# A change to a kernel

A Trainium2 kernel in raw Bass. Each change is traced through the code before it is run; then its result is given, and at the end why.

## The inputs

From the reference program:

~~~python
D_MODEL = 1024
BATCH = 1
SEQ = 128
DEPTH = 2
DEC_BATCH = 1
DEC_SEQ = 128
PAST_LEN = 128
GRID_W = 64
HEAD_DIM = 64
W_GROUP = D_MODEL // 4
H_GDN = W_GROUP // HEAD_DIM
H_RET = W_GROUP // HEAD_DIM
H_NAT = W_GROUP // HEAD_DIM
SC_WIDTH = W_GROUP
GDN_CONV = 3
SC_CONV = 3
CHUNK = 64
WIN_ROWS = 8
WIN_COLS = 16
QBLOCK = 128
ROPE_BASE = 10000.0
N_GROUPS = 4
EXPERTS_PER_GROUP = 8
N_EXPERTS = N_GROUPS * EXPERTS_PER_GROUP
TOP_K = 2
EXPERT_FF = 256
EPS = 1e-6
IN_SIZES = (3 * W_GROUP, W_GROUP, 2 * H_GDN, 2 * H_GDN, 3 * W_GROUP, W_GROUP, 3 * W_GROUP, 3 * SC_WIDTH)
IN_WIDTH = 3 * W_GROUP + W_GROUP + 4 * H_GDN + 4 * W_GROUP + 3 * W_GROUP + 3 * SC_WIDTH
kernel_name = 'hybrid_diffusion_parallel_heads_step'
~~~

The reference program's inputs, by name, type and shape:

~~~text
x_prompt: float32 [1, 128, 1024]
x_sample: float32 [1, 128, 1024]
state_gdn: float32 [1, 2, 2, 4, 64, 64]
state_ret: float32 [1, 2, 2, 4, 64, 64]
cache_nat_k: float32 [1, 2, 128, 4, 64]
cache_nat_v: float32 [1, 2, 128, 4, 64]
c: float32 [1, 1024]
c_ctx: float32 [1024]
ada_w: float32 [2, 1024, 6144]
ada_b: float32 [2, 6144]
norm_mix_w: float32 [2, 1024]
norm_ffn_w: float32 [2, 1024]
w_in: float32 [2, 1024, 3600]
gdn_conv_w: float32 [2, 3, 768]
gdn_a_log: float32 [2, 2, 4]
gdn_dt_bias: float32 [2, 2, 4]
gdn_norm_w: float32 [2, 64]
ret_gamma_logit: float32 [2, 2, 4]
nat_q_norm_w: float32 [2, 64]
nat_k_norm_w: float32 [2, 64]
nat_rpb: float32 [2, 4, 15, 31]
sc_conv_w: float32 [2, 3, 256]
w_out: float32 [2, 1024, 1024]
router_group_w: float32 [2, 1024, 4]
router_group_b: float32 [2, 4]
router_expert_w: float32 [2, 1024, 32]
router_expert_b: float32 [2, 32]
moe_w_gate: float32 [2, 32, 1024, 256]
moe_w_up: float32 [2, 32, 1024, 256]
moe_w_down: float32 [2, 32, 256, 1024]
~~~

## The kernel

This version passes the check below. Parts that the changes do not touch are left out, as marked.

~~~python
import math
from contextlib import ExitStack
import numpy as np
import concourse.bass as bass
from concourse import mybir
F32 = mybir.dt.float32
I32 = mybir.dt.int32
F32R = mybir.dt.float32r
ACT = mybir.ActivationFunctionType
ALU = mybir.AluOpType
AX = mybir.AxisListType
P = 128
D_MODEL, DEPTH = 1024, 2
KT = D_MODEL // P
NS = 2
TOK = NS * P
HEADS, HD = 4, 64
GRID_W, WIN_ROWS, WIN_COLS = 64, 8, 16
N_GROUPS, PER_GROUP, FF = 4, 8, 256
N_EXPERTS = N_GROUPS * PER_GROUP
ROUTER = N_GROUPS + N_EXPERTS
EPS = 1e-6
BIG = 1e30
QK_SCALE = HD ** -0.5
LEVELS = 7
RING, SLOT = 4, 6144
ADA_SLOTS, IN_SLOTS, OUT_SLOTS = 8, 5, 3
HEAD_SLOTS = ADA_SLOTS + IN_SLOTS + OUT_SLOTS
ADA_TILES = 6
ADA_FIRST = 3
ADA_UNITS = ADA_TILES * KT
def ada_piece(s, level):
    own = ADA_FIRST + (2 if s == 0 else 4)
    if level < 0:
        return own, 0, 2 * ADA_UNITS // 3
    if level == 0:
        return own, 2 * ADA_UNITS // 3, ADA_UNITS // 3
    if s == 0:
        return ADA_FIRST + 3, (level - 1) * (ADA_UNITS // 6), ADA_UNITS // 6
    return None, 0, 0
def ada_load(i):
    return i if i < ADA_FIRST else i + IN_SLOTS
def in_load(i):
    return ADA_FIRST + i
def out_load(i):
    return ADA_SLOTS + IN_SLOTS + i
TOKCOLS = 16 + 2 * HEADS * HD
OUT_TILES = (4, 2, 2)
assert HEAD_SLOTS % RING == 0 and N_EXPERTS % RING == 0
def layout(*parts):
    at, out = 0, {}
    for name, width in parts:
        out[name] = slice(at, at + width)
        at += width
    return out, at
CONST, CONST_W = layout(
# ... lines 57 to 60 left out
PARAM, PARAM_W = layout(
# ... lines 62 to 65 left out
ARENA, ARENA_W = layout(
# ... lines 67 to 69 left out
GROUP_W = 8 * 512
PER = dict(
# ... lines 72 to 87 left out
    route_oh=1, ht_mm=4, rank_mm=1, flag=1,
    ht_hi=4, ht_lo=4, sel=1, ga_mm=8, ga_hi=8, ga_lo=8, cg_mm=1, cg_dve=1, st_mm=2, st_act=2,
    half_mm=32, gu_mm=32, tr_mm=32, hi_a=31, hi_b=31, lo_a=31, lo_b=31, g_silu=32, g_act=32, act_t=32, yg_hi=4, yg_lo=5,
    scatter_mm=4,
)
def build_trunk(nc, src, dst):
    with ExitStack() as ctx:
        def sb(name, *shape):
            return ctx.enter_context(nc.sbuf_tensor(name, list(shape), F32))
        def two_types(name, *shape):
            with nc.sbuf_tensor(name, list(shape), F32) as plain:
                pass
            rounded = ctx.enter_context(nc.sbuf_tensor(name + "_r", list(shape), F32R))
            return plain, rounded
# ... lines 102 to 131 left out
        most = ctx.enter_context(nc.sbuf_tensor("most", [P, 1], I32))
        ps = ctx.enter_context(nc.psum_tensor("ps", [P, 8, 512], F32))
        sem = {name: ctx.enter_context(nc.semaphore(name)) for name in PER}
        slot_in = [ctx.enter_context(nc.semaphore(f"slot_in{j}")) for j in range(RING)]
        const_in = ctx.enter_context(nc.semaphore("const_in"))
        cond_in = ctx.enter_context(nc.semaphore("cond_in"))
        cond_zero = ctx.enter_context(nc.semaphore("cond_zero"))
        cond_e = ctx.enter_context(nc.semaphore("cond_silu"))
        state_out = ctx.enter_context(nc.semaphore("state_out"))
        kv_out = ctx.enter_context(nc.semaphore("kv_out"))
        y_out = ctx.enter_context(nc.semaphore("y_out"))
        chain_dve = ctx.enter_context(nc.semaphore("chain_dve"))
        chain_act = ctx.enter_context(nc.semaphore("chain_act"))
        def C(name):
            return const[:, CONST[name]]
        def Q(name):
            return param[:, PARAM[name]]
        def A(name):
            return arena[:, ARENA[name]]
        def bc(ap, *shape):
            return ap.broadcast_to([P, *shape])
# ... lines 153 to 169 left out
        def group(g, part):
            at = g0 + g * GROUP_W + part * 512
            return arena[:, at:at + 512].rearrange("p (h c) -> p h c", h=HEADS)
# ... lines 173 to 189 left out
        def three(ap):
            return ap.rearrange("p (k c) -> p k c", k=KT)
        def halves(ap):
            return ap.rearrange("p (b n) -> p b n", b=2)
# ... lines 194 to 200 left out
        assert after_w + 1600 <= ARENA_W
        ht_hi = param_r[:, PARAM["ck"].start:PARAM["ck"].start + 2048].rearrange("p (s n) -> p s n", s=2)
        ht_lo = h_lo.rearrange("p k t -> p (k t)").rearrange("p (s n) -> p s n", s=2)
        norm2 = arena[:, 0:2048]
# ... lines 205 to 213 left out
        after = [C("after_f"), C("after_b")]
# ... lines 215 to 218 left out
        def bank(b, width=512):
            return ps[:, b, 0:width]
        def heads(ap):
            return ap.rearrange("p (h c) -> p h c", h=HEADS)
        def unit_slot(v):
            return 1 + v // 3, slice(v % 3 * 2 * P, (v % 3 + 1) * 2 * P)
        def tiles768(ap, cols):
            return ap.rearrange("p (k n) -> p k n", k=KT)[:, :, cols]
        def proj_bank(u):
            return (u + 2) % 8
        block = ctx.enter_context(nc.Block())
        def rise(layer, name, n):
            return layer * PER[name] + n
        class Links:
            def __init__(self):
                self.count = 0
            def next(self):
                self.count += 1
                return self.count
            def restart(self):
                self.count = 0
        @block.sync
        def _(sp):
            sp.dma_start(condT[:], src["condT"]).then_inc(cond_in, 16)
            def ring_in(n, what):
                rows, width = what
                sp.dma_start(ring[n % RING][:, 0:width], rows).then_inc(slot_in[n % RING], 16)
# ... lines 246 to 253 left out
            def head_slot(l, i):
                name, part, width, _, _ = loads[i]
                if name == "w_tok":
                    return src[name][l], width
                if name == "w_out":
                    return src[name][l][:, part:part + width], width
                return src[name][l, part], width
            def slot_free(l, i):
                if i < HEAD_SLOTS:
                    _, _, _, name, n = loads[i]
                    sp.wait_ge(sem[name], rise(l, name, n))
                else:
                    sp.wait_ge(sem["down_mm"], rise(l, "down_mm", i - HEAD_SLOTS + 1))
            for l in range(DEPTH):
# ... lines 268 to 281 left out
                for e in range(RING):
                    slot_free(l, HEAD_SLOTS - RING + e)
                    ring_in(e, (src["moe"][l, e], SLOT))
                with sp.Fori(1, N_EXPERTS // RING) as turn:
                    e4 = turn * RING
                    for j in range(RING):
# ... lines 288 to 294 left out
        def _(pe):
            mm = nc.tensor.matmul
            def in_slot(l, i):
                pe.wait_ge(slot_in[i % RING], l * (16 * (HEAD_SLOTS + N_EXPERTS) // RING) + 16 * (i // RING + 1))
            with pe.Fori(0, DEPTH) as l:
                pe.wait_ge(cond_e, 1)
                pe.wait_ge(sem["layer_done"], rise(l, "layer_done", 1))
                def ada(i, bank_in, units=range(ADA_UNITS)):
                    if units[0] == 0:
                        in_slot(l, ada_load(i))
                    slot = ring[ada_load(i) % RING][:]
                    for u in units:
                        m, k = divmod(u, KT)
                        lead = 2 * (ADA_TILES - 1 - m)
                        j = 32 * (k % 4)
                        last = mm(ps[j:j + 32, bank_in, 0:P], condp[:, k, lead:lead + 32], slot[:, k * 768 + m * P:k * 768 + (m + 1) * P],
                                  start=u < 4, stop=u >= ADA_UNITS - 4, tile_position=(0, j), skip_group_check=True)
                    if units[-1] == ADA_UNITS - 1:
                        last.then_inc(sem["ada_mm"], 1)
                def ada_transpose(i, bank_out):
                    pe.wait_ge(const_in, 32)
                    pe.wait_ge(sem["ada_row"], rise(l, "ada_row", i + 1))
                    mm(ps[:, bank_out, 0:2 * ADA_TILES], adarow, C("fold"),
                       start=True, stop=True).then_inc(sem["ada_tr"], 1)
# ... lines 319 to 328 left out
                def norm_sum(squares, part, bank_in, tiles):
                    pe.wait_ge(sem["norm_sq"], rise(l, "norm_sq", part))
                    for k in tiles:
                        last = mm(bank(bank_in, TOK), C("ones"), squares[:, k * TOK:(k + 1) * TOK], start=k == 0, stop=k == KT - 1)
                    if tiles[-1] == KT - 1:
                        last.then_inc(sem["norm_mm"], 1)
# ... lines 335 to 593 left out
                        last.then_inc(sem["ht_mm"], 1)
# ... lines 595 to 600 left out
                mm(ps[:, 1, 8:12], C("ones"), oh4[:, 1], start=False, stop=True).then_inc(sem["rank_mm"], 1)
                pe.wait_ge(const_in, 32)
                pe.wait_ge(sem["flag"], rise(l, "flag", 1))
                def split_products(out, slot_lo, at, x_hi, x_lo, start, stop):
                    hi, lo = w_hi[:, at:at + P], slot_lo[:, at:at + P]
                    mm(out, hi, x_hi, start=start, stop=False, skip_group_check=True)
                    mm(out, hi, x_lo, start=False, stop=False, skip_group_check=True)
                    return mm(out, lo, x_hi, start=False, stop=stop, skip_group_check=True)
                def first_products(e, j, which, name):
                    slot_lo = ring_r[j][:]
                    for fblk in range(2):
                        for k in range(KT):
                            last = split_products(ps[:, 4 + 2 * (j % 2) + which, fblk * TOK:(fblk + 1) * TOK], slot_lo,
                                                  which * 2048 + k * FF + fblk * P, h_hi[:, k, :], h_lo[:, k, :],
                                                  k == 0, k == KT - 1)
                    last.then_inc(sem[name], 1)
                def down(e, j, final):
                    slot_lo = ring_r[j][:]
                    for f8 in range(KT):
                        for kk in range(2):
                            last = split_products(ps[:, f8 // 2, (f8 % 2) * TOK:(f8 % 2 + 1) * TOK], slot_lo,
                                                  4096 + kk * D_MODEL + f8 * P, gated_hi[:, j % 2, kk, :], sg_lo[:, j % 2, kk, :],
                                                  False, final and f8 % 2 == 1 and kk == 1)
                    last.then_inc(sem["down_mm"], 1)
                def step(e, j, first=1, last=False):
                    nxt = (j + 1) % RING
                    if not last:
                        pe.wait_ge(sem["lo_gate"], rise(l, "lo_gate", e + 2))
                        if first > 0:
                            pe.wait_ge(sem["silu"], rise(l, "silu", e))
                        first_products(e + 1, nxt, 0, "gate_mm")
                        pe.wait_ge(sem["lo_up"], rise(l, "lo_up", e + 2))
                        if first > 0:
                            pe.wait_ge(sem["prod"], rise(l, "prod", e))
                        first_products(e + 1, nxt, 1, "up_mm")
                    if first >= 0:
                        pe.wait_ge(sem["lo_down"], rise(l, "lo_down", e + 1))
                        pe.wait_ge(sem["act_lo"], rise(l, "act_lo", e + 1))
                        down(e, j, last)
                def gate_up(e, j, group, first_half):
                    hi = w_hi[:, 0:4096].rearrange("p (w k n) -> p k w n", w=2, k=KT)
                    lo = ring_r[j][:, 0:4096].rearrange("p (w k n) -> p k w n", w=2, k=KT)
                    out = bank((j % 2)).rearrange("p (w n) -> p w n", w=2)
                    for k in range(0, 4) if first_half else range(4, KT):
                        x_hi, x_lo = hg_hi[:, k, group:group + P], hg_lo[:, k, group:group + P]
                        mm(out, x_hi, hi[:, k], start=k == 0, stop=False)
                        mm(out, x_lo, hi[:, k], start=False, stop=False)
                        last = mm(out, x_hi, lo[:, k], start=False, stop=k == KT - 1)
                    last.then_inc(sem["half_mm" if first_half else "gu_mm"], 1)
                def gathered_step(e, i, turn, last=False):
                    nxt = (i + 1) % RING
                    group = (turn + (i + 1) // PER_GROUP) * P
                    if not last:
                        if i >= 0:
                            pe.wait_ge(sem["lo_a"], rise(l, "lo_a", e + 1))
                        gate_up(e + 1, nxt, group, True)
                    if i >= 0:
                        pe.wait_ge(sem["g_act"], rise(l, "g_act", e + 1))
                        for kk in range(2):
                            done = nc.tensor.transpose(ps[:, 2 + i % 2, kk * P:(kk + 1) * P], gat[:, i % 2, kk * P:(kk + 1) * P], ident)
                        done.then_inc(sem["tr_mm"], 1)
                    if not last:
                        if i >= 0:
                            pe.wait_ge(sem["lo_b"], rise(l, "lo_b", e + 1))
                        gate_up(e + 1, nxt, group, False)
                    if i >= 0:
                        pe.wait_ge(sem["act_t"], rise(l, "act_t", e + 1))
                        if i == 0:
                            pe.wait_ge(sem["yg_lo"], rise(l, "yg_lo", turn + 1))
                        for half in range(2):
                            for kk in range(2):
                                at = 4096 + kk * D_MODEL + half * 512
                                done = mm(bank(4 + half), act_t[:, i % 2, kk * P:(kk + 1) * P], ring[i % RING][:, at:at + 512],
                                          start=i == 0 and kk == 0, stop=i == PER_GROUP - 1 and kk == 1, skip_group_check=True)
                        done.then_inc(sem["down_mm"], 1)
                fullest = pe.value_load(most[0:1, 0:1], min_val=0, max_val=TOK)
                with pe.If(fullest < P + 1):
                    pe.wait_ge(sem["sel"], rise(l, "sel", 1))
                    pe.wait_ge(sem["ht_hi"], rise(l, "ht_hi", 4))
                    pe.wait_ge(sem["ht_lo"], rise(l, "ht_lo", 4))
                    for k in range(KT):
                        if k >= 4:
                            pe.wait_ge(sem["ga_lo"], rise(l, "ga_lo", k - 3))
                        for n, (x, s) in enumerate((x, s) for s in range(NS) for x in (ht_hi, ht_lo)):
                            last = mm(bank((6, 7, 0, 1)[k % 4]), x[:, s, k * P:(k + 1) * P], sel_r[:, s].rearrange("p g c -> p (g c)"),
                                      start=n == 0, stop=n == 3)
                        last.then_inc(sem["ga_mm"], 1)
                    for g in range(N_GROUPS):
                        for n, (x, s) in enumerate((x, s) for s in range(NS) for x in (c8_hi, c8_lo)):
                            last = mm(ps[:, 4, g * PER_GROUP:(g + 1) * PER_GROUP], sel_r[:, s, g, :], x[:, s, :], start=n == 0, stop=n == 3)
                    last.then_inc(sem["cg_mm"], 1)
                    for g in range(N_GROUPS):
                        for s in range(NS):
                            last = nc.tensor.transpose(ps[:, 2 + g // 2, (g % 2) * TOK + s * P:(g % 2) * TOK + (s + 1) * P], sel[:, s, g, :], ident)
                        if g % 2:
                            last.then_inc(sem["st_mm"], 1)
                    pe.wait_ge(sem["ga_lo"], rise(l, "ga_lo", KT))
                    pe.wait_ge(sem["st_act"], rise(l, "st_act", 2))
                    pe.wait_ge(sem["lo_up"], rise(l, "lo_up", 1))
                    gathered_step(-1, -1, 0)
                    for e in range(N_EXPERTS):
                        gathered_step(e, e % PER_GROUP, e // PER_GROUP, last=e == N_EXPERTS - 1)
                    pe.wait_ge(sem["yg_lo"], rise(l, "yg_lo", N_GROUPS + 1))
                    for f in range(KT):
                        for n, (y, g) in enumerate((y, g) for g in range(N_GROUPS) for y in (hg_hi, hg_lo)):
                            last = mm(ps[:, f // 2, (f % 2) * TOK:(f % 2 + 1) * TOK], y[:, f, g * P:(g + 1) * P], sel_t[:, g, :],
                                      start=n == 0, stop=n == 2 * N_GROUPS - 1)
                        if f % 2:
                            last.then_inc(sem["scatter_mm"], 1)
                    for name, n in (("cb_mm", 16), ("gate_mm", 32), ("up_mm", 32)):
                        pe.sem_inc(sem[name], n)
                with pe.Else():
                    pe.wait_ge(sem["route_dve"], rise(l, "route_dve", 1))
                    for q in range(N_EXPERTS // 2):
                        b = q % 4
                        if q >= 4:
                            name = "cb_dve" if q % 2 else "cb_act"
                            pe.wait_ge(sem[name], rise(l, name, (q - 4) // 2 + 1))
                        for n in range(4):
                            last = mm(ps[:, b, n * P:(n + 1) * P], bc(comb[:, n % 2, 2 * q + n // 2:2 * q + n // 2 + 1], P), ident,
                                      start=True, stop=True)
                        last.then_inc(sem["cb_mm"], 1)
                    pe.wait_ge(sem["cb_act"], rise(l, "cb_act", 8))
                    pe.wait_ge(sem["cb_dve"], rise(l, "cb_dve", 8))
                    for b in range(4):
                        mm(bank(b), C("zeros"), const[:, 0:512], start=True, stop=False, skip_group_check=True)
                    pe.wait_ge(sem["h_hi"], rise(l, "h_hi", 2))
                    pe.wait_ge(sem["h_lo"], rise(l, "h_lo", 2))
                    step(-1, RING - 1, first=-1)
                    step(0, 0, first=0)
                    for e in range(1, RING):
                        step(e, e)
                    with pe.Fori(1, N_EXPERTS // RING - 1) as turn:
                        for j in range(RING):
                            step(turn * RING + j, j)
                    for e in range(N_EXPERTS - RING, N_EXPERTS):
                        step(e, e % RING, last=e == N_EXPERTS - 1)
                    for name in ("ga_mm", "cg_mm", "st_mm", "half_mm", "gu_mm", "tr_mm", "scatter_mm"):
                        pe.sem_inc(sem[name], PER[name])
        @block.scalar
        def _(act):
            go = nc.scalar.activation
            act.wait_ge(cond_in, 16)
            act.wait_ge(cond_zero, 1)
            go(condp[:, :, 2 * (ADA_TILES - 1):2 * ADA_TILES], condT[:], ACT.Silu).then_inc(cond_e, 1)
            act.wait_ge(const_in, 32)
            with act.Fori(0, DEPTH) as l:
                links = Links()
                def norm_stats(n):
                    if n == 1:
                        act.wait_ge(sem["layer_done"], rise(l, "layer_done", 1))
                        go(norm, xT[:].rearrange("p k t -> p (k t)"), ACT.Square).then_inc(sem["norm_sq"], 1)
                    else:
                        at = 0
                        for i, tiles in enumerate(OUT_TILES):
                            act.wait_ge(sem["res_dve"], rise(l, "res_dve", i + 1))
                            go(norm2[:, at * TOK:(at + tiles) * TOK], xT[:, at:at + tiles, :].rearrange("p k t -> p (k t)"),
                               ACT.Square).then_inc(sem["norm_sq"], 1)
                            at += tiles
                    act.wait_ge(sem["norm_mm"], rise(l, "norm_mm", n))
                    go(rstd[:], bank(1 if n == 1 else 5, TOK), ACT.Ln, bias=EPS, scale=1.0 / D_MODEL).then_inc(chain_act, 1)
                    act.wait_ge(chain_act, links.next())
                    go(rstd[:], rstd[:], ACT.Exp, scale=-0.5).then_inc(sem["norm_rs"], 1)
                    act.wait_ge(sem["h_scaled"], rise(l, "h_scaled", 2 * n - 1))
                    which, sh = (0, 0) if n == 1 else (1, 24)
                    for k in range(4):
                        for s in range(NS):
                            t = hT[:, k, s * P:(s + 1) * P]
                            last = go(t, t, ACT.Identity, bias=adaT[:, sh + k, s:s + 1], scale=scale1[:, which, k, s:s + 1])
                    last.then_inc(sem["h_act"], 1)
                def ada_rows(i, bank_in):
                    act.wait_ge(sem["ada_mm"], rise(l, "ada_mm", i + 1))
                    if i > 0:
                        act.wait_ge(sem["ada_tr"], rise(l, "ada_tr", i))
                    go(adarow, ps[:, bank_in, 0:P], ACT.Copy).then_inc(sem["ada_row"], 1)
                for i in range(ADA_FIRST):
                    ada_rows(i, 6 + i % 2)
                norm_stats(1)
                act.wait_ge(sem["h_dve"], rise(l, "h_dve", 1))
                act.wait_ge(sem["h_act"], rise(l, "h_act", 1))
                go(ph_hi, hT[:], ACT.Copy).then_inc(sem["h_hi"], 1)
                def unit_high(v):
                    i, cols = unit_slot(v)
                    if v % 3 == 0:
                        n = in_load(i)
                        act.wait_ge(slot_in[n % RING], l * (16 * (HEAD_SLOTS + N_EXPERTS) // RING) + 16 * (n // RING + 1))
                    if v > 1:
                        act.wait_ge(sem["proj_mm"], rise(l, "proj_mm", v + 2))
                    go(pw_hi[v % 2], tiles768(ring[in_load(i) % RING][:], cols), ACT.Copy).then_inc(sem["p_hi"], 1)
                def copy_unit(u, out, how=ACT.Copy):
                    act.wait_ge(sem["proj_mm"], rise(l, "proj_mm", u + 1))
                    go(out, bank(proj_bank(u)), how).then_inc(sem["proj_act"], 1)
# ... lines 793 to 878 left out
                    act.wait_ge(sem["vt_mm"], rise(l, "vt_mm", s + 1))
                    if s == 0:
                        act.wait_ge(sem["ks_mm"], rise(l, "ks_mm", 1))
                    go(vtok[:, s, :], ps[:, 7, 0:256], ACT.Copy).then_inc(sem["vt_act"], 1)
                    if s == 1:
                        act.wait_ge(sem["qd_mm"], rise(l, "qd_mm", 1))
                        go(qdec.rearrange("p g j c -> p (g j c)"), bank(7), ACT.Exp).then_inc(sem["qd_exp"], 1)
                    ada_rows(ADA_FIRST + 2 + 2 * s, 6 + s)
                    for b in range(1, LEVELS):
                        for g in range(2):
                            act.wait_ge(sem["inv_dmm"], rise(l, "inv_dmm", (s * LEVELS + b) * 2 + g + 1))
                            go(group(g, 5).rearrange("p h c -> p (h c)"), bank(2 + g), ACT.Copy).then_inc(sem["inv_dev"], 1)
                        if s == 0 and b == LEVELS - 1:
                            ada_rows(ADA_FIRST + 3, 6)
                act.wait_ge(sem["go_dve"], rise(l, "go_dve", 2))
                go(group(0, 3).rearrange("p h c -> p (h c)"), og.rearrange("p j s c -> p (j s c)"), ACT.Square).then_inc(sem["gn_sq"], 1)
                act.wait_ge(sem["gn_mm"], rise(l, "gn_mm", 1))
                t = group(0, 4).rearrange("p h c -> p (h c)")
                go(t, bank(7), ACT.Ln, bias=EPS, scale=1.0 / HD).then_inc(chain_act, 1)
                act.wait_ge(chain_act, links.next())
                go(t, t, ACT.Exp, scale=-0.5).then_inc(sem["gn_rs"], 1)
                def high(e, j, part, name, freed=None):
                    if part == 0:
                        act.wait_ge(slot_in[j], (l * ((HEAD_SLOTS + N_EXPERTS) // RING) + HEAD_SLOTS // RING + 1) * 16 + (e - j) * (16 // RING))
                    if freed:
                        act.wait_ge(sem[freed], rise(l, freed, e))
                    at = part * 2048
                    go(w_hi[:, at:at + 2048], ring[j][:, at:at + 2048], ACT.Copy).then_inc(sem[name], 1)
                act.wait_ge(sem["gn_out"], rise(l, "gn_out", 1))
                high(0, 0, 0, "hi_gate")
                high(0, 0, 1, "hi_up")
                norm_stats(2)
                act.wait_ge(sem["route_d1"], rise(l, "route_d1", 1))
                go(rs_[:, 0:8], rs_[:, 0:8], ACT.Exp).then_inc(sem["route_exp1"], 1)
                act.wait_ge(sem["route_d2"], rise(l, "route_d2", 1))
                go(rs_[:, 12:14], rs_[:, 12:14], ACT.Exp).then_inc(sem["route_exp2"], 1)
                act.sem_clear(chain_act)
                links.restart()
                def step(e, j, first=1, ahead=2):
                    if ahead > 0:
                        act.wait_ge(sem["gate_mm"], rise(l, "gate_mm", e + 2))
                        if first > 0:
                            act.wait_ge(sem["down_mm"], rise(l, "down_mm", e))
                        go(sg[:, (j + 1) % 2].rearrange("p f t -> p (f t)"), bank(4 + 2 * ((j + 1) % 2)), ACT.Silu).then_inc(sem["silu"], 1)
                    if ahead > 1:
                        high(e + 2, (j + 2) % RING, 0, "hi_gate", "gate_mm")
                        high(e + 2, (j + 2) % RING, 1, "hi_up", "up_mm")
                    if ahead > 0:
                        act.wait_ge(sem["act_dve"], rise(l, "act_dve", e + 2))
                        go(gated_hi[:, (j + 1) % 2].rearrange("p f t -> p (f t)"), sg[:, (j + 1) % 2].rearrange("p f t -> p (f t)"),
                           ACT.Copy).then_inc(sem["act_hi"], 1)
                        high(e + 1, (j + 1) % RING, 2, "hi_down", "down_mm" if first >= 0 else None)
                def high_half(e, j, name, freed, part):
                    if part == 0:
                        act.wait_ge(slot_in[j], (l * ((HEAD_SLOTS + N_EXPERTS) // RING) + HEAD_SLOTS // RING + 1) * 16 + (e - j) * (16 // RING))
                    act.wait_ge(sem[freed], rise(l, freed, e))
                    cols = slice(part * 1024, part * 1024 + 1024)
                    go(w_hi[:, 0:4096].rearrange("p (w n) -> p w n", w=2)[:, :, cols],
                       ring[j][:, 0:4096].rearrange("p (w n) -> p w n", w=2)[:, :, cols], ACT.Copy).then_inc(sem[name], 1)
                def gathered_step(e, i, turn, ahead=2):
                    if ahead > 1:
                        high_half(e + 2, (i + 2) % RING, "hi_a", "half_mm", 0)
                    if ahead > 0:
                        act.wait_ge(sem["gu_mm"], rise(l, "gu_mm", e + 2))
                        go(g_silu[:, (i + 1) % 2], bank((i + 1) % 2, FF), ACT.Silu).then_inc(sem["g_silu"], 1)
                    if ahead > 1:
                        high_half(e + 2, (i + 2) % RING, "hi_b", "gu_mm", 1)
                    if i == PER_GROUP - 1:
                        act.wait_ge(sem["down_mm"], rise(l, "down_mm", e + 1))
                        go(hg_hi[:, :, bass.ds(turn * P, P)], ps[:, 4:6, :].rearrange("p b (k c) -> p (b k) c", c=P), ACT.Copy).then_inc(sem["yg_hi"], 1)
                for n in range(4):
                    act.wait_ge(sem["ht_mm"], rise(l, "ht_mm", n + 1))
                    go(ht_hi[:, n // 2, (n % 2) * 512:(n % 2 + 1) * 512], bank(2 + n), ACT.Copy).then_inc(sem["ht_hi"], 1)
                act.wait_ge(const_in, 32)
                act.wait_ge(sem["flag"], rise(l, "flag", 1))
                fullest = act.value_load(most[0:1, 0:1], min_val=0, max_val=TOK)
                with act.If(fullest < P + 1):
                    for k in range(KT):
                        act.wait_ge(sem["ga_mm"], rise(l, "ga_mm", k + 1))
                        go(hg_hi[:, k, :], bank((6, 7, 0, 1)[k % 4]), ACT.Copy).then_inc(sem["ga_hi"], 1)
                    for n in range(2):
                        act.wait_ge(sem["st_mm"], rise(l, "st_mm", n + 1))
                        go(sel_t[:, 2 * n:2 * n + 2, :].rearrange("p g t -> p (g t)"), bank(2 + n), ACT.Copy).then_inc(sem["st_act"], 1)
                    gathered_step(-1, -1, 0)
                    with act.Fori(0, N_GROUPS - 1) as turn:
                        for i in range(PER_GROUP):
                            gathered_step(turn * PER_GROUP + i, i, turn)
                    for i in range(PER_GROUP):
                        gathered_step(N_EXPERTS - PER_GROUP + i, i, N_GROUPS - 1, ahead=PER_GROUP - 1 - i)
                    for name, n in (("cb_act", 8), ("h_hi", 1), ("silu", 32), ("hi_gate", 31), ("hi_up", 31), ("hi_down", 32), ("act_hi", 32)):
                        act.sem_inc(sem[name], n)
                with act.Else():
                    for q in range(0, N_EXPERTS // 2, 2):
                        act.wait_ge(sem["cb_mm"], rise(l, "cb_mm", q + 1))
                        go(cb[:, 2 * q:2 * q + 2, :].rearrange("p e t -> p (e t)"), bank(q % 4), ACT.Copy).then_inc(sem["cb_act"], 1)
                    act.wait_ge(sem["route_mm"], rise(l, "route_mm", 1))
                    go(h_hi, hT[:], ACT.Copy).then_inc(sem["h_hi"], 1)
                    step(-1, RING - 1, first=-1)
                    step(0, 0, first=0)
                    for e in range(1, RING):
                        step(e, e)
                    with act.Fori(1, N_EXPERTS // RING - 1) as turn:
                        for j in range(RING):
                            step(turn * RING + j, j)
                    for e in range(N_EXPERTS - RING, N_EXPERTS - 1):
                        step(e, e % RING, ahead=N_EXPERTS - 1 - e)
                    for name in ("ga_hi", "st_act", "hi_a", "hi_b", "g_silu", "yg_hi"):
                        act.sem_inc(sem[name], PER[name])
        @block.vector
        def _(dve):
            V = nc.vector
            tt, ts, stt, copy = V.tensor_tensor, V.tensor_scalar, V.scalar_tensor_tensor, V.tensor_copy
            V.memset(natm[:], 0.0).then_inc(sem["layer_done"], 1)
            dve.wait_ge(const_in, 32)
            with dve.Fori(0, DEPTH) as l:
                links = Links()
                dve.wait_ge(sem["layer_done"], rise(l, "layer_done", 1))
                dve.wait_ge(sem["param_dma"], rise(l, "param_dma", 16))
                tt(Q("nat_bias").rearrange("p (a c) -> p a c", c=GRID_W), Q("nat_bias").rearrange("p (a c) -> p a c", c=GRID_W),
                          bc(C("colmask").unsqueeze(1), 2 * HEADS, GRID_W), ALU.add).then_inc(chain_dve, 1)
                dve.wait_ge(chain_dve, links.next())
                def ada_columns(i, bank_out):
                    dve.wait_ge(sem["ada_tr"], rise(l, "ada_tr", i + 1))
                    m = slice(ADA_TILES * i, ADA_TILES * (i + 1))
                    tt(adaT[:, m, :], ps[:, bank_out, 0:2 * ADA_TILES].rearrange("p (m s) -> p m s", s=NS),
                       bc(Q("ada_b")[:, m].unsqueeze(2), ADA_TILES, NS), ALU.add).then_inc(sem["ada_dve"], 1)
                def norm_scale(n, at, name):
                    stt(scale1[:, n], adaT[:, at:at + KT, :], 1.0, bc(Q(name).unsqueeze(2), KT, NS), ALU.add, ALU.mult).then_inc(chain_dve, 1)
                    dve.wait_ge(chain_dve, links.next())
                for i in range(ADA_FIRST):
                    ada_columns(i, 5)
                dve.wait_ge(sem["ada_dve"], rise(l, "ada_dve", ADA_FIRST))
                norm_scale(0, 8, "norm_mix")
                def modulate(n):
                    dve.wait_ge(sem["norm_rs"], rise(l, "norm_rs", n))
                    for half in range(2):
                        k4 = slice(4 * half, 4 * half + 4)
                        tt(hT[:, k4, :], xT[:, k4, :], bc(rstd[:].unsqueeze(1), 4, TOK), ALU.mult).then_inc(sem["h_scaled"], 1)
                    dve.wait_ge(sem["h_scaled"], rise(l, "h_scaled", 2 * n))
                    which, sh = (0, 0) if n == 1 else (1, 24)
                    for k in range(4, KT):
                        for s in range(NS):
                            t = hT[:, k, s * P:(s + 1) * P]
                            last = ts(t, t, scale1[:, which, k, s:s + 1], adaT[:, sh + k, s:s + 1], ALU.mult, ALU.add)
                    last.then_inc(sem["h_dve"], 1)
                modulate(1)
                dve.wait_ge(sem["zeroed"], rise(l, "zeroed", 1))
                for s in range(NS):
                    dve.wait_ge(sem["proj_mm"], rise(l, "proj_mm", 1 + s))
                    v_in = bank(proj_bank(s)).rearrange("p (a i d) -> p a i d", i=2, d=HD)
                    v_out = vp[:, s].rearrange("p r j n -> p (r j) n")
                    copy(v_out[:, :, 0:HD], v_in[:, :, 0, :])
                    copy(v_out[:, :, P + HD:256], v_in[:, :, 1, :]).then_inc(sem["proj_dve"], 1)
# ... lines 1032 to 1041 left out
                def unit_low(v):
                    dve.wait_ge(sem["p_hi"], rise(l, "p_hi", v + 1))
                    i, cols = unit_slot(v)
                    tt(tiles768(ring_r[in_load(i) % RING][:], cols), tiles768(ring[in_load(i) % RING][:], cols), pw_hi[v % 2],
                       ALU.subtract).then_inc(sem["p_lo"], 1)
                def conv_tap(tap, out, inp, taps, tiles):
                    for m in range(tiles):
                        k = taps[:, 3 * m + tap:3 * m + tap + 1]
                        t = inp[:, m, :, tap:tap + P]
                        o = out(m)
                        last = ts(o, t, k, None, ALU.mult) if tap == 0 else stt(o, t, k, o, ALU.mult, ALU.add)
                    return last
# ... lines 1054 to 1152 left out
                def states(out, first):
                    for i in range(2):
                        lo = slice(64 * i, 64 * i + 64)
                        last = copy(out[lo], ps[lo, first:first + 2, :].rearrange("p d (j n) -> p d j n", j=2)[:, :, :, 192 * i:192 * i + HD])
                    return last
# ... lines 1158 to 1247 left out
                def residual(gate, tiles):
                    for f in tiles:
                        for s in range(NS):
                            t = xT[:, f, s * P:(s + 1) * P]
                            last = stt(t, ps[:, f // 2, (f % 2) * TOK + s * P:(f % 2) * TOK + (s + 1) * P],
                                       adaT[:, gate + f, s:s + 1], t, ALU.mult, ALU.add)
                    return last
                def low(e, j, part, name, made):
                    dve.wait_ge(sem[made], rise(l, made, e + 1))
                    at = part * 2048
                    tt(ring_r[j][:, at:at + 2048], ring[j][:, at:at + 2048], w_hi[:, at:at + 2048], ALU.subtract).then_inc(sem[name], 1)
# ... lines 1259 to 1302 left out
                    if n == 0:
                        stt(els, oh1, -BIG, els, ALU.mult, ALU.add).then_inc(chain_dve, 1)
                        dve.wait_ge(chain_dve, links.next())
                tt(e2, m2, m1, ALU.subtract).then_inc(sem["route_d2"], 1)
                dve.wait_ge(sem["route_exp1"], rise(l, "route_exp1", 1))
                V.tensor_reduce(gs, gd, AX.X, ALU.add).then_inc(chain_dve, 1)
                dve.wait_ge(chain_dve, links.next())
                V.reciprocal(gw, gs).then_inc(chain_dve, 1)
                dve.wait_ge(chain_dve, links.next())
                dve.wait_ge(sem["route_exp2"], rise(l, "route_exp2", 1))
                ts(tw, e2, 1.0, None, ALU.add).then_inc(chain_dve, 1)
                dve.wait_ge(chain_dve, links.next())
                V.reciprocal(tw, tw).then_inc(chain_dve, 1)
                dve.wait_ge(chain_dve, links.next())
                tt(tw, tw, gw, ALU.mult).then_inc(chain_dve, 1)
                dve.wait_ge(chain_dve, links.next())
                tt(e2, e2, tw, ALU.mult).then_inc(chain_dve, 1)
                dve.wait_ge(chain_dve, links.next())
                tt(oh1, oh1, bc(tw.unsqueeze(2), 2, PER_GROUP), ALU.mult)
                tt(oh2, oh2, bc(e2.unsqueeze(2), 2, PER_GROUP), ALU.mult).then_inc(chain_dve, 1)
                dve.wait_ge(chain_dve, links.next())
                tt(c8, oh1, oh2, ALU.add).then_inc(chain_dve, 1)
                dve.wait_ge(chain_dve, links.next())
                dve.wait_ge(sem["rank_mm"], rise(l, "rank_mm", 1))
                V.tensor_reduce(gs[:, 0:1], ps[:, 1, 8:12], AX.X, ALU.max)
                tt(tmp4, ps[:, 1, 0:8].rearrange("p (s n) -> p s n", s=2), oh4, ALU.mult).then_inc(chain_dve, 1)
                dve.wait_ge(chain_dve, links.next())
                V.tensor_reduce(pick, tmp4, AX.X, ALU.add)
                copy(most[:], gs[:, 0:1]).then_inc(chain_dve, 1)
                dve.wait_ge(chain_dve, links.next())
                dve.sem_clear(chain_dve)
                links.restart()
                tt(by_group, bc(oh4.unsqueeze(3), 2, N_GROUPS, PER_GROUP), bc(c8.unsqueeze(2), 2, N_GROUPS, PER_GROUP), ALU.mult).then_inc(sem["route_dve"], 1)
                dve.wait_ge(sem["route_dve"], rise(l, "route_dve", 1))
                dve.sem_inc(sem["flag"], 1)
                def step(e, j, ahead=2):
                    if ahead > 1:
                        low(e + 2, (j + 2) % RING, 0, "lo_gate", "hi_gate")
                    if ahead > 0:
                        dve.wait_ge(sem["silu"], rise(l, "silu", e + 2))
                        dve.wait_ge(sem["up_mm"], rise(l, "up_mm", e + 2))
                        b = (j + 1) % 2
                        t = sg[:, b].rearrange("p f t -> p (f t)")
                        tt(t, t, bank(5 + 2 * b), ALU.mult).then_inc(sem["prod"], 1)
                        dve.wait_ge(sem["prod"], rise(l, "prod", e + 2))
                        weight = arena[:, bass.ds((e + 1) * TOK, TOK)]
                        tt(sg[:, b], sg[:, b], bc(weight.unsqueeze(1), 2, TOK), ALU.mult).then_inc(sem["act_dve"], 1)
                    if ahead > 1:
                        low(e + 2, (j + 2) % RING, 1, "lo_up", "hi_up")
                    if ahead > 0:
                        dve.wait_ge(sem["act_hi"], rise(l, "act_hi", e + 2))
                        tt(sg_lo[:, b], sg[:, b], gated_hi[:, b], ALU.subtract).then_inc(sem["act_lo"], 1)
                        low(e + 1, (j + 1) % RING, 2, "lo_down", "hi_down")
                def low_half(e, j, name, made, part):
                    dve.wait_ge(sem[made], rise(l, made, e))
                    cols = slice(part * 1024, part * 1024 + 1024)
                    raw_w, low_w, high_w = (a.rearrange("p (w n) -> p w n", w=2)[:, :, cols]
                                            for a in (ring[j][:, 0:4096], ring_r[j][:, 0:4096], w_hi[:, 0:4096]))
                    tt(low_w, raw_w, high_w, ALU.subtract).then_inc(sem[name], 1)
                def gathered_step(e, i, turn, ahead=2):
                    if i >= 0:
                        dve.wait_ge(sem["tr_mm"], rise(l, "tr_mm", e + 1))
                        copy(act_t[:, i % 2], bank(2 + i % 2, FF)).then_inc(sem["act_t"], 1)
                    if ahead > 1:
                        low_half(e + 2, (i + 2) % RING, "lo_a", "hi_a", 0)
                    if ahead > 0:
                        dve.wait_ge(sem["g_silu"], rise(l, "g_silu", e + 2))
                        b = (i + 1) % 2
                        stt(gat[:, b], ps[:, b, FF:2 * FF], cg[:, bass.ds(e + 1, 1)], g_silu[:, b], ALU.mult, ALU.mult).then_inc(sem["g_act"], 1)
                    if ahead > 1:
                        low_half(e + 2, (i + 2) % RING, "lo_b", "hi_b", 1)
                    if i == PER_GROUP - 1:
                        dve.wait_ge(sem["yg_hi"], rise(l, "yg_hi", turn + 1))
                        tt(hg_lo[:, :, bass.ds(turn * P, P)], ps[:, 4:6, :].rearrange("p b (k c) -> p (b k) c", c=P),
                           hg_hi[:, :, bass.ds(turn * P, P)], ALU.subtract).then_inc(sem["yg_lo"], 1)
                fullest = dve.value_load(most[0:1, 0:1], min_val=0, max_val=TOK)
                with dve.If(fullest < P + 1):
                    slot_of = g_silu[:, 0].rearrange("p (s c) -> p s c", s=2)
                    tt(slot_of, bc(C("cross_f").unsqueeze(1), 2, P), bc(pick.unsqueeze(2), 2, P), ALU.is_equal).then_inc(chain_dve, 1)
                    dve.wait_ge(chain_dve, 1)
                    tt(sel_r, bc(slot_of.unsqueeze(2), 2, N_GROUPS, P), bc(oh4.unsqueeze(3), 2, N_GROUPS, P), ALU.mult)
                    copy(c8_hi, c8).then_inc(chain_dve, 1)
                    dve.wait_ge(chain_dve, 2)
                    tt(c8_lo, c8, c8_hi, ALU.subtract).then_inc(sem["sel"], 1)
                    for n in range(4):
                        dve.wait_ge(sem["ht_hi"], rise(l, "ht_hi", n + 1))
                        cols = slice((n % 2) * 512, (n % 2 + 1) * 512)
                        tt(ht_lo[:, n // 2, cols], bank(2 + n), ht_hi[:, n // 2, cols], ALU.subtract).then_inc(sem["ht_lo"], 1)
                    for k in range(KT):
                        dve.wait_ge(sem["ga_hi"], rise(l, "ga_hi", k + 1))
                        tt(hg_lo[:, k, :], bank((6, 7, 0, 1)[k % 4]), hg_hi[:, k, :], ALU.subtract).then_inc(sem["ga_lo"], 1)
                    dve.wait_ge(sem["cg_mm"], rise(l, "cg_mm", 1))
                    copy(cg, ps[:, 4, 0:N_EXPERTS]).then_inc(sem["cg_dve"], 1)
                    dve.wait_ge(const_in, 32)
                    dve.wait_ge(sem["cg_dve"], rise(l, "cg_dve", 1))
                    dve.sem_clear(chain_dve)
                    dve.sem_inc(sem["yg_lo"], 1)
                    gathered_step(-1, -1, 0)
                    with dve.Fori(0, N_GROUPS - 1) as turn:
                        for i in range(PER_GROUP):
                            gathered_step(turn * PER_GROUP + i, i, turn)
                    for i in range(PER_GROUP):
                        gathered_step(N_EXPERTS - PER_GROUP + i, i, N_GROUPS - 1, ahead=PER_GROUP - 1 - i)
                    for name, n in (("cb_dve", 8), ("h_lo", 1), ("lo_gate", 31), ("lo_up", 31), ("lo_down", 32), ("prod", 32),
                                    ("act_dve", 32), ("act_lo", 32)):
                        dve.sem_inc(sem[name], n)
                    for f in range(0, KT, 2):
                        dve.wait_ge(sem["scatter_mm"], rise(l, "scatter_mm", f // 2 + 1))
                        last = residual(40, range(f, f + 2))
                    last.then_inc(sem["layer_done"], 1)
                with dve.Else():
                    for q in range(1, N_EXPERTS // 2, 2):
                        dve.wait_ge(sem["cb_mm"], rise(l, "cb_mm", q + 1))
                        copy(cb[:, 2 * q:2 * q + 2, :].rearrange("p e t -> p (e t)"), bank(q % 4)).then_inc(sem["cb_dve"], 1)
                    dve.wait_ge(sem["h_hi"], rise(l, "h_hi", 2))
                    tt(h_lo, hT[:], h_hi, ALU.subtract).then_inc(sem["h_lo"], 1)
                    dve.wait_ge(const_in, 32)
                    dve.wait_ge(sem["cb_act"], rise(l, "cb_act", 8))
                    dve.wait_ge(sem["cb_dve"], rise(l, "cb_dve", 8))
                    for e in range(-1, RING):
                        step(e, e % RING)
                    with dve.Fori(1, N_EXPERTS // RING - 1) as turn:
                        for j in range(RING):
                            step(turn * RING + j, j)
                    for e in range(N_EXPERTS - RING, N_EXPERTS - 1):
                        step(e, e % RING, ahead=N_EXPERTS - 1 - e)
                    dve.wait_ge(sem["down_mm"], rise(l, "down_mm", N_EXPERTS))
                    residual(40, range(KT)).then_inc(sem["layer_done"], 1)
                    for name in ("sel", "ht_lo", "ga_lo", "cg_dve", "lo_a", "lo_b", "g_act", "act_t", "yg_lo"):
                        dve.sem_inc(sem[name], PER[name])
        @block.gpsimd
        def _(pool):
            G = nc.gpsimd
            G.memset(condp[:], 0.0).then_inc(cond_zero, 1)
            with pool.Fori(0, DEPTH) as l:
                pool.wait_ge(const_in, 32)
                pool.wait_ge(sem["layer_done"], rise(l, "layer_done", 1))
                zeros = C("zeros")
                G.tensor_tensor(raw[:, :, :, 0:130:129].rearrange("p m s t -> p (m s) t"), zeros[:, 0:24].rearrange("p (a b) -> p a b", b=2),
                                zeros[:, 0:24].rearrange("p (a b) -> p a b", b=2), ALU.mult)
                G.memset(A("vp"), 0.0)
                G.memset(ub[:, :, :, 0:130:129].rearrange("p m s t -> p (m s) t"), 0.0).then_inc(sem["zeroed"], 1)
                pool.wait_ge(sem["zeroed"], rise(l, "zeroed", 1))
                pool.wait_ge(const_in, 32)
                pool.wait_ge(sem["proj_mm"], rise(l, "proj_mm", 15))
                G.tensor_tensor(arena[:, ARENA["npad"].start:ARENA["npad"].start + P], zeros, zeros, ALU.mult)
                G.memset(arena[:, ARENA["npad"].start + P:ARENA["rpad"].stop], 0.0)
                G.memset(A("gpad"), 0.0).then_inc(sem["zeroed"], 1)
                pool.wait_ge(const_in, 32)
                pool.wait_ge(sem["qk_dve"], rise(l, "qk_dve", 1))
                G.tensor_copy(npad[64:P, :, :, 1, :].rearrange("p j s c -> p (j s) c"),
                              natqk[64:P, 2:4, :].rearrange("p m (s c) -> p (m s) c", s=2)).then_inc(sem["pad_pool"], 1)
                pool.wait_ge(const_in, 32)
# ... lines 1456 to 1499 left out
def constants():
# ... lines 1501 to 1503 left out
    def put(name, a):
        c[:, CONST[name]] = a
# ... lines 1506 to 1527 left out
    put("colmask", np.tile(np.where(inside, 0.0, -BIG), (P // GRID_W, 1)))
# ... lines 1529 to 1538 left out
def kernel(x_prompt, x_sample, state_gdn, state_ret, cache_nat_k, cache_nat_v, c, c_ctx,
# ... lines 1540 to 1545 left out
    A = np.asarray
    def feat(a):
        a = A(a)
        return np.swapaxes(a.reshape(*a.shape[:-1], -1, P), -1, -2)
    def rows(a):
        a = A(a)
        return np.moveaxis(a.reshape(*a.shape[:-2], -1, P, a.shape[-1]), -3, -2)
# ... lines 1553 to 1572 left out
    def put(name, a):
        par[:, :, PARAM[name]] = a
    def everywhere(a):
        return np.broadcast_to(A(a).reshape(DEPTH, 1, -1), (DEPTH, P, A(a)[0].size))
    def pair(a):
        return np.concatenate([A(a), A(a)], 1)[:, :, None]
# ... lines 1579 to 1616 left out
    src = {n: nc.dram_tensor(f"in_{n}", list(a.shape), F32, kind="ExternalInput").ap() for n, a in arrays.items()}
    outs = dict(yT=(P, KT, TOK), nkT=(DEPTH, P, 2, P), nv=(DEPTH, P, 2, 2, HD), s_ret=(DEPTH, P, 4 * HD), s_gdn=(DEPTH, P, 4 * HD))
    dst = {n: nc.dram_tensor(f"out_{n}", list(shape), F32, kind="ExternalOutput").ap() for n, shape in outs.items()}
# ... lines 1620 to 1622 left out
    def state(a):
        return np.asarray(a).reshape(DEPTH, 2, HD, 2, 2, HD).transpose(0, 3, 4, 1, 2, 5).reshape(1, DEPTH, 2, HEADS, HD, HD)
# ... lines 1625 to 1629 left out
~~~

## The check

Each version is built for the chip and then run in the instruction-level simulator with its race detector on. The run must end, and the outputs must be finite and agree with the reference within bounds. A version can fail by a data race, a semaphore race, a deadlock, NaN or inf, wrong values, a read of memory that it has not written, or a refusal by the build. The simulator fills memory that was never written with NaN and refuses most reads of bytes that still belong to an earlier tile. The race detector takes semaphore waits and drains, with what follows from them, as order. Queue order serves between TensorE's matmuls and transposes, except in the row-tile case below; on another engine it does not order a compute instruction's write after an earlier compute instruction's read, whatever the distance. It also counts as data races, when nothing orders them, two engines on one PSUM bank and 32-partition quadrant, reads included; two matmuls from different row tiles of one tiling mode into one bank and quadrant; and two Pool instructions in which different Q7 cores both read or both write the same 16 partitions, the cores being counted from each operand's start partition. A wait on an engine's compute instruction covers its earlier compute instructions. Most reads of SBUF or PSUM bytes last written under another tensor's name are refused, padding included.

## Change 1, to the kernel above

~~~diff
--- before.py
+++ after.py
@@ -674,7 +674,7 @@
                                           start=i == 0 and kk == 0, stop=i == PER_GROUP - 1 and kk == 1, skip_group_check=True)
                         done.then_inc(sem["down_mm"], 1)
                 fullest = pe.value_load(most[0:1, 0:1], min_val=0, max_val=TOK)
-                with pe.If(fullest < P + 1):
+                with pe.If(fullest < P * l + 1):
                     pe.wait_ge(sem["sel"], rise(l, "sel", 1))
                     pe.wait_ge(sem["ht_hi"], rise(l, "ht_hi", 4))
                     pe.wait_ge(sem["ht_lo"], rise(l, "ht_lo", 4))
@@ -952,7 +952,7 @@
                 act.wait_ge(const_in, 32)
                 act.wait_ge(sem["flag"], rise(l, "flag", 1))
                 fullest = act.value_load(most[0:1, 0:1], min_val=0, max_val=TOK)
-                with act.If(fullest < P + 1):
+                with act.If(fullest < P * l + 1):
                     for k in range(KT):
                         act.wait_ge(sem["ga_mm"], rise(l, "ga_mm", k + 1))
                         go(hg_hi[:, k, :], bank((6, 7, 0, 1)[k % 4]), ACT.Copy).then_inc(sem["ga_hi"], 1)
@@ -1376,7 +1376,7 @@
                         tt(hg_lo[:, :, bass.ds(turn * P, P)], ps[:, 4:6, :].rearrange("p b (k c) -> p (b k) c", c=P),
                            hg_hi[:, :, bass.ds(turn * P, P)], ALU.subtract).then_inc(sem["yg_lo"], 1)
                 fullest = dve.value_load(most[0:1, 0:1], min_val=0, max_val=TOK)
-                with dve.If(fullest < P + 1):
+                with dve.If(fullest < P * l + 1):
                     slot_of = g_silu[:, 0].rearrange("p (s c) -> p s c", s=2)
                     tt(slot_of, bc(C("cross_f").unsqueeze(1), 2, P), bc(pick.unsqueeze(2), 2, P), ALU.is_equal).then_inc(chain_dve, 1)
                     dve.wait_ge(chain_dve, 1)
~~~

### Trace

1. The diff, by hunk.
- PE: the branch test becomes `fullest < P * l + 1`, that is 1 at l=0 and 129 at l=1.
- ACT: the same test.
- DVE: the same test.
No operand, shape, semaphore or PSUM index changes. Only the choice between `If` and `Else` changes, per layer.

2. Which side runs? `most` holds the largest of four group counts over 256 tokens (`gs[:, 0:1]` is the max of `ps[:, 1, 8:12]`). That maximum is at least 64. At l=0, 64 < 1 is false, so all three engines take `Else`. At l=1 the test is the old one. The three engines read the same word with the same l, so they cannot split.

3. Is the expression legal? `rise` already forms l times a constant plus n for waits. `P * l` puts the integer first and sits on the right of a comparison. No printed line shows a refusal of that, so the verdict does not rest on it.

4. Do the semaphore totals balance when layer 0 takes `Else`?
- PE adds ga_mm 8, cg_mm 1, st_mm 2, half_mm, gu_mm and tr_mm 32 each, scatter_mm 4.
- ACT adds ga_hi 8, st_act 2, hi_a and hi_b 31, g_silu 32, yg_hi 4.
- DVE adds sel 1, ht_lo 4, ga_lo 8, cg_dve 1, lo_a and lo_b 31, g_act and act_t 32, yg_lo 5.
Each equals its PER entry. Layer 1 then waits sel >= 2, ga_mm >= 9 and yg_lo >= 6, values that need the layer 0 additions and the real ones. Each of these semaphores is raised by one engine, so no foreign increment fills a wait.

5. Does the dense loop finish? For e=-1, PE waits lo_gate 1 and makes gate_mm 1. ACT makes silu 1 and hi_gate 2 after gate_mm 1; DVE then makes lo_gate 2. For e=0, PE waits lo_gate 2 and lo_up 2, then lo_down 1 and act_lo 1, and down makes down_mm 1. Mid trip e=12 waits silu 12 and prod 12, both made in earlier steps. The last, e=31, only waits lo_down 32 and act_lo 32. down_mm reaches 32, which the SP ring loads and the DVE residual need. No cycle appears.

6. chain_dve is cleared before the branch and the `Else` does not raise it. Layer 1 starts with `chain_dve` at 0, so its waits count from the right base.

7. PSUM at the start of `Else` is next. ACT, before the branch, runs `go(ht_hi[...], bank(2 + n), ACT.Copy)` for n=0..3, reading banks 2, 3, 4 and 5. Who holds PE off those banks? The `If` begins with `pe.wait_ge(sem["ht_hi"], rise(l, "ht_hi", 4))`. The `Else` begins with route_dve only. Its q=0 and q=1 use banks 0 and 1; q=2 writes `ps[:, 2, ...]` and q=3 writes bank 3. The cb_act/cb_dve waits start at q=4.

8. Could flag or route_dve carry the order? DVE raises both after waits on route_exp1, route_exp2 and rank_mm. ACT's route_exp2 instruction precedes the ht_hi copies, so it covers none of them. A DVE wait on ht_hi ahead of route_d2 would block ACT itself. DVE reads no ht_hi before the branch in the printed lines after route_d2. PE lines 595 to 600 are left out; an ht_hi wait there would close this, but it would make the `If` wait redundant.

9. Banks 4 and 5 are separate: `first_products` reaches bank 4 only after `cb_act` 8, and ACT's cb copies follow its ht_hi copies, so a wait on them covers the reads. Banks 2 and 3 have no such wait before q=2 and q=3. The Trainium skill's page on PSUM states that a TensorE write and a ScalarE read of one bank and quadrant must be kept apart by a semaphore.

10. Bank 1 at q=1 is closed: DVE's reads of the rank counts precede route_dve, on which PE waits. `h_hi` in `Else` waits route_mm; `h_lo` waits h_hi 2. These hold.

11. Weighing: counts balance, the loop ends, and the dense arithmetic appears complete, so deadlock and wrong values are unlikely. The fault on the printed lines is that layer 0 now enters the dense side, where PE writes banks 2 and 3 with nothing ordering it after ACT's ht_hi reads. The expected first failure is a PSUM data race, with the unseen PE lines the main doubt.

Verdict before the run: it fails with a data race (chance of passing: 36 in 100).

### Result

The version failed with a data race.

~~~text
PsumBankConflict: PSUM bank conflict (core 0): PE WRITE(ps) and the earlier Activation READ(ps) both use PSUM bank 2, partitions 0-31, and nothing orders them: the earlier instruction is Activation instruction #138 and engine PE is only synchronized with Activation instructions through #137.
Prior Instruction I-5922 : ACT Activation wait:S[ht_mm]>=R[Activation_tmp_5572] out=[dt.float32r@param_r_set+955:[[3003, 128], [1, 512]]] in=[dt.float32@ps_set+1024:[[4096, 128], [1, 512]], 0, 1, 0] func=ActivationFunctionType.Copy  update:S[ht_hi]++1
Current Instruction I-3596 :  PE Matmult out=[dt.float32@ps_set+1024:[[4096, 128], [1, 128]]] in=[dt.float32@const_set:[[3798, 128], [1, 128]], dt.float32@comb_set+4:[[64, 128], [0, 128]]] start_tensor_calc=True stop_tensor_calc=True tile_size=(128, 128) tile_position=(0, 0) 
~~~

## Trying a fix

Step 7 found this fault. The message's bank 2 is read by ACT instruction #138, an ht_hi copy, while PE, known to ACT only through #137, writes `comb` products there. A repair must hold PE until ht_hi reaches its fourth count, which also covers bank 3.

~~~diff
--- before.py
+++ after.py
@@ -712,4 +712,5 @@
                 with pe.Else():
                     pe.wait_ge(sem["route_dve"], rise(l, "route_dve", 1))
+                    pe.wait_ge(sem["ht_hi"], rise(l, "ht_hi", 4))
                     for q in range(N_EXPERTS // 2):
                         b = q % 4
~~~

ACT makes all four ht_hi copies before either branch, so the count of 4 is reached without help from PE's `Else`, and no cycle arises. The wait orders every copy out of banks 2 to 5 before q=2 and q=3. No total changes. The remaining risk is a second fault in the dense side of layer 0, for example arena bytes still in use by left-out lines, or in the passage to layer 1. Chance of passing: 80 in 100.

The patched version passed the check.

The run confirms that the wait cures the race and that layer 0 runs its dense side to the end; nothing was run on a chip. The change is kept. In the cause, "PE, known to ACT only through #137" is reversed: PE is synchronized with ACT through #137. "A repair must hold PE until ht_hi reaches its fourth count" asks too much: copy n=0 reads bank 2 and copy n=1 reads bank 3, so a count of 1 before q=2 and of 2 before q=3 would be enough, and the `cb_act` waits already cover banks 4 and 5. Placed before the loop, the wait also holds q=0 and q=1, which write banks 0 and 1, so their overlap with the copies is given up.

## Why change 1 failed

Two engines on one PSUM bank and quadrant need a semaphore between them; the message and the Trainium skill's page on PSUM give that rule. Before the change the `ht_hi` wait in PE's `If` protected these banks; the passing original suggests that layer 0 took that side. By that page a real overlap on a chip raises `PSUM_COLLISION` and mostly gives wrong read data. Whether the two overlap in time is not run.

The trace in hindsight. The trace's verdict was right. Step 7 is false in "The `If` begins with" the `ht_hi` wait: it begins with `sel`, and `ht_hi` is second. Step 8 left lines 595 to 600 open; the failure shows that they hold no sufficient `ht_hi` wait. Step 3 left the expression's legality open; the failing version reached the simulator, so the build took it. Steps 4, 5 and 6 are supported by the patched version, which runs layer 0 dense and then layer 1 to the end. The try's forecast left room for a second fault in the dense side or in the passage to layer 1; the check found none.

To carry over. When a changed condition sends a run into the other side of a branch, list the waits that stand only in the side left behind. For each PSUM bank that an engine first reads or writes in the new side, find the wait that orders it after the other engines' last reads and writes there before the branch. For other memory, do the same wherever one of the two accesses is a write.
